# A change to a kernel

A Trainium2 kernel in raw Bass. Each change is traced through the code before it is run; then its result is given, and at the end why.

## The inputs

From the reference program:

~~~python
D_MODEL = 1024
BATCH = 1
SEQ = 512
DEPTH = 2
ATT_WIDTH = D_MODEL // 2
ATT_DIM = 64
ATT_HEADS = ATT_WIDTH // ATT_DIM
ATT_KV_HEADS = 2
KV_WIDTH = ATT_KV_HEADS * ATT_DIM
ROPE_DIM = ATT_DIM // 4
ROPE_THETA = 500000.0
CMP_BLOCK = 32
CMP_STRIDE = 16
SEL_BLOCK = 64
SEL_TOPK = 16
WINDOW = 512
Q_BLOCK = 128
FORCE_BONUS = 1.0e4
M_WIDTH = D_MODEL - ATT_WIDTH
M_HEADS = 4
M_DIM = M_WIDTH // M_HEADS
M_CHUNK = 64
M_CONV = 4
D_FF = ((8 * D_MODEL // 3 + 127) // 128) * 128
FFN_CONV = 3
RMS_EPS = 1e-6
IN_SIZES = (ATT_WIDTH, KV_WIDTH, KV_WIDTH, KV_WIDTH, KV_WIDTH, KV_WIDTH, KV_WIDTH,
            3 * ATT_HEADS, 2 * M_WIDTH, M_WIDTH, 2 * M_HEADS, M_WIDTH)
IN_COLS = sum(IN_SIZES)
kernel_name = 'hybrid_nsa_mlstm_convffn_adaln'
_drawn_inputs = setup_inputs
def setup_inputs(seed: int = 0) -> dict:
    key = jax.random.key(seed)
    ks = jax.random.split(key, 24)
    n = jax.random.normal
    L_ = DEPTH
    x = n(ks[0], (BATCH, SEQ, D_MODEL), jnp.float32)
    c = n(ks[1], (BATCH, D_MODEL), jnp.float32)
    offset = jax.random.randint(ks[2], (BATCH, 1), 0, 4096, dtype=jnp.int32)
    positions = offset + jnp.arange(SEQ, dtype=jnp.int32)[None, :]
    f_bias = jnp.linspace(3.0, 6.0, M_HEADS, dtype=jnp.float32)[None, :] + 0.1 * n(ks[3], (L_, M_HEADS))
    i_bias = 0.1 * n(ks[4], (L_, M_HEADS))
    return {
        'x': x,
        'c': c,
        'positions': positions,
        'norm1_g': 1.0 + 0.05 * n(ks[5], (L_, D_MODEL)),
        'norm2_g': 1.0 + 0.05 * n(ks[6], (L_, D_MODEL)),
        'ada_w': n(ks[7], (L_, D_MODEL, 6 * D_MODEL)) * (0.5 * D_MODEL ** -0.5),
        'ada_b': 0.02 * n(ks[8], (L_, 6 * D_MODEL)),
        'w_in': n(ks[9], (L_, D_MODEL, IN_COLS)) * D_MODEL ** -0.5,
        'cmp_pos': 0.1 * n(ks[10], (L_, 2, CMP_BLOCK, ATT_DIM)),
        'cmp_w1': n(ks[11], (L_, 2, CMP_BLOCK * ATT_DIM, ATT_DIM)) * (CMP_BLOCK * ATT_DIM) ** -0.5,
        'cmp_w2': n(ks[12], (L_, 2, ATT_DIM, ATT_DIM)) * ATT_DIM ** -0.5,
        'att_norm_g': 1.0 + 0.05 * n(ks[13], (L_, ATT_WIDTH)),
        'm_conv_w': n(ks[14], (L_, M_CONV, 2 * M_WIDTH)) * M_CONV ** -0.5,
        'm_conv_b': 0.02 * n(ks[15], (L_, 2 * M_WIDTH)),
        'm_gate_b': jnp.concatenate([i_bias, f_bias], axis=-1),
        'm_norm_g': 1.0 + 0.05 * n(ks[16], (L_, M_WIDTH)),
        'w_out': n(ks[17], (L_, D_MODEL, D_MODEL)) * D_MODEL ** -0.5,
        'ffn_up': n(ks[18], (L_, D_MODEL, 2 * D_FF)) * D_MODEL ** -0.5,
        'ffn_conv_w': n(ks[19], (L_, FFN_CONV, D_FF)) * FFN_CONV ** -0.5,
        'ffn_conv_b': 0.02 * n(ks[20], (L_, D_FF)),
        'ffn_down': n(ks[21], (L_, D_FF, D_MODEL)) * D_FF ** -0.5,
        'final_g': 1.0 + 0.05 * n(ks[22], (D_MODEL,)),
    }
def setup_inputs(seed=0):
    import zlib
    import numpy as np
    out = dict(_drawn_inputs(seed))
    spreads = {}
    factors = {'norm2_g': 2.8, 'att_norm_g': 3.295, 'm_conv_b': 8.0, 'm_norm_g': 3.756, 'ffn_conv_b': 8.0}
    for name, (base, spread) in spreads.items():
        noise = np.random.default_rng([zlib.crc32(name.encode()), seed]).standard_normal(out[name].shape)
        drawn = base * np.exp(spread * noise) if base else spread * noise
        out[name] = __import__('jax').numpy.asarray(drawn.astype(out[name].dtype))
    for name, factor in factors.items():
        out[name] = (out[name] * factor).astype(out[name].dtype)
    return out
~~~

## The kernel

This version passes the check below. Parts that the changes do not touch are left out, as marked.

~~~python
from contextlib import ExitStack
import numpy as np
import concourse.bass as bass
from concourse import mybir
dt = mybir.dt
F32, F32R, BF16 = dt.float32, dt.float32r, dt.bfloat16
ALU = mybir.AluOpType
ACT = mybir.ActivationFunctionType
AX = mybir.AxisListType
P = 128
D = 1024
T = 512
L = 2
KD = D // P
TT = T // P
F = 2816
KF = F // P
NH, DH, NG = 8, 64, 2
R = NH // NG
MH, MD = 4, 128
# ... lines 21 to 31 left out
PARS = [("ada_b", 48), ("norm1_g", KD), ("norm2_g", KD), ("m_conv_w", 4 * KD), ("cmp_pos", CB),
        ("ffn_conv_b", KF), ("m_conv_b", KD), ("ffn_conv_w", 3 * KF), ("att_norm_g", KD // 2),
        ("m_norm_g", KD // 2)]
AB, N1, N2, MW, CP, FB, MB, FW, MG = (sum(n for _, n in PARS[:i]) for i in range(9))
NPAR = sum(n for _, n in PARS)
U_QKV, U_MV, U_MO, U_MQK, U_OUT, U_UP, U_DOWN, UNITS = 0, 6, 8, 10, 14, 18, 40, 52
SLOT = 2048
RAW, HI = 3, 2
AUNITS = 24
ARING = 4
EARLY = 8
# ... lines 43 to 68 left out
def build(nc, x, c, positions, norm1_g, norm2_g, ada_w, ada_b, w_in, cmp_pos, cmp_w1, cmp_w2,
# ... lines 70 to 72 left out
    with ctx:
# ... lines 74 to 85 left out
        xT = place("xT", [P, KD, T])
# ... lines 87 to 95 left out
        w_raw = place("w_raw", [P, RAW, SLOT])
        w_lo = place("w_lo", [P, RAW, SLOT], F32R, at=raw_at)
        w_hi = place("w_hi", [P, HI, SLOT], F32R)
# ... lines 99 to 102 left out
        asum = place("asum", [P, 2, T], at=hm_at)
        craw = [sq[:], hm[:, 2, :], late_craw[:, 0, :], late_craw[:, 1, :]]
        ident = place("ident", [P, P])
# ... lines 106 to 110 left out
        eps = place("eps", [P, 1])
        ms = place("ms", [P, TT])
        root = place("root", [P, TT])
        tiny = place("tiny", [P, 1])
        par_all = place("par_all", [P, 4, P])
        par = place("par", [P, NPAR])
        cact = place("cact", [P, KD])
        mod = place("mod", [P, 48])
        am = place("am", [P, 2, KD])
# ... lines 120 to 166 left out
        asum0 = place("asum0", [P, 2, T], at=mixt_at - 8256)
        a_mqk = place("a_mqk", [P, 2, SLOT], at=mqk_at)
        a_tok = place("a_tok", [P, 2, SLOT], at=tok_at + 16384)
        a_early = a_slot + [a[:, i, :] for a in (a_mqk, a_tok) for i in range(2)]
        a_out = [a_tok[:, 0, :], a_tok[:, 1, :], a_raw[:, 0, :], a_mqk[:, 0, :], a_mqk[:, 1, :]]
        a_half = [a_raw[:, 1, i * 2 * T:(i + 1) * 2 * T] for i in range(2)]
        xtok = place("xtok", [P, TT, D], at=tok_at)
        otok = place("otok", [P, TT, D], at=mixt_at)
        prow = place("prow", [P, 4, P], at=late)
# ... lines 176 to 203 left out
        psum = ctx.enter_context(nc.psum_tensor("psum", [P, 8, T], F32))
        bank = [psum[:, i, :] for i in range(8)]
        def sem(name):
            return ctx.enter_context(nc.semaphore(name))
        s_w = [sem(f"s_w{i}") for i in range(RAW)]
        s_a = [sem(f"s_a{i}") for i in range(ARING)]
        s_e = [sem(f"s_e{i}") for i in range(EARLY)]
        s_n = [sem(f"s_n{i}") for i in range(2)]
        s_nused = sem("s_nused")
        s_asum, s_ag = sem("s_asum"), sem("s_ag")
        s_cw = sem("s_cw")
        s_x, s_par, s_pos, s_out = sem("s_x"), sem("s_par"), sem("s_pos"), sem("s_out")
# ... lines 216 to 221 stand in the diff
        s_sql, s_xh = sem("s_sql"), sem("s_xh")
        s_hm, s_hhi, s_hlo = sem("s_hm"), sem("s_hhi"), sem("s_hlo")
        s_proj = sem("s_proj")
        s_qev, s_pev, s_mvev, s_moev = (sem(n) for n in ("s_qev", "s_pev", "s_mvev", "s_moev"))
        s_vone = sem("s_vone")
        s_cv1, s_cv2, s_cv3 = sem("s_cv1"), sem("s_cv2"), sem("s_cv3")
        s_craw = sem("s_craw")
        s_rope = sem("s_rope")
        s_ift, s_ib, s_ln, s_rows, s_col, s_acol = (sem(n) for n in
                                                    ("s_ift", "s_ib", "s_ln", "s_rows", "s_col", "s_acol"))
        s_tp, s_thi, s_tev = sem("s_tp"), sem("s_thi"), sem("s_tev")
        s_hid, s_hids, s_cmp, s_cmpev = sem("s_hid"), sem("s_hids"), sem("s_cmp"), sem("s_cmpev")
        s_cS, s_csub, s_cexp, s_cT, s_cTev, s_cO, s_cev = (sem(n) for n in (
            "s_cS", "s_csub", "s_cexp", "s_cT", "s_cTev", "s_cO", "s_cev"))
        s_gat = sem("s_gat")
        s_S, s_nm, s_ST, s_exp, s_PV = (sem(n) for n in ("s_S", "s_nm", "s_ST", "s_exp", "s_PV"))
        s_nr, s_nrow = sem("s_nr"), sem("s_nrow")
        s_qm = sem("s_qm")
        s_gated, s_comb, s_asq = sem("s_gated"), sem("s_comb"), sem("s_asq")
        s_mS, s_mW, s_mWS = sem("s_mS"), sem("s_mW"), sem("s_mWS")
        s_pick, s_rc = sem("s_pick"), sem("s_rc")
        s_mO, s_mev = sem("s_mO"), sem("s_mev")
        s_rt2, s_mixa, s_mixm = sem("s_rt2"), sem("s_mixa"), sem("s_mixm")
        s_mT, s_mhi, s_mlo = sem("s_mT"), sem("s_mhi"), sem("s_mlo")
        s_xu = sem("s_xu")
        s_y1, s_y2, s_z, s_fv, s_fhi, s_flo = (sem(n) for n in (
            "s_y1", "s_y2", "s_z", "s_fv", "s_fhi", "s_flo"))
        s_fin, s_yT, s_yev = sem("s_fin"), sem("s_yT"), sem("s_yev")
# ... lines 250 to 263 left out
        def unit_used(eng, l, u):
            eng.wait_ge(s_used, l * UNITS + (u + 1 + CREDIT))
# ... lines 266 to 282 left out
        loads, where, tile_rows = [], {}, []
        for i, tile in enumerate(tiles):
            row = 0
            for name, src in tile:
                loads.append((i, row, src))
# ... lines 288 to 290 left out
            tile_rows.append(row)
        CROW, FROW = where["c"], where["final_g"]
        step_of = {name: n for name, n in PARS}
        step_of["ffn_conv_w"] = where["ffn_conv_w1"] - where["ffn_conv_w"]
        @block.sync
        def _(sp):
            for t in range(TT):
# ... lines 298 to 307 stand in the diff
                    sp.wait_ge(s_used, l * UNITS + u - RAW + 1 + CREDIT)
                for dst, src in parts:
                    sp.dma_start(dst, src).then_inc(s_w[slot_of(l, u)], 16)
            def slot(l, u, k, n):
                return w_raw[:, slot_of(l, u), 0:k * n].rearrange("p (k n) -> p k n", k=k)
            def load_rows(l, u, w, col, n):
                half = (u % 2) * 4
                src = w.rearrange("l (k p) n -> l p k n", p=P)
                for i in range(2):
                    yield (slot(l, u, 4, n)[:, 2 * i:2 * i + 2, :],
                           src[l, :, half + 2 * i:half + 2 * i + 2, col:col + n])
# ... lines 319 to 326 left out
            def load_ada(j):
                sp.wait_ge(s_aused, EARLY)
                sp.dma_start(a_slot[j % ARING].rearrange("p (k n) -> p k n", k=KD // 2), ada_rows(0, j))\
                    .then_inc(s_a[j % ARING], 16)
            def load_out(j):
# ... lines 332 to 338 left out
                else:
                    sp.wait_ge(s_aused, j - 5 + 1)
                sp.dma_start(a_out[i % 5].rearrange("p (k n) -> p k n", k=KD // 2), ada_rows(0, j))\
                    .then_inc(s_e[i], 16)
# ... lines 343 to 351 left out
            def load_w_in(l, u):
                if u < 4:
                    load(l, u, load_rows(l, u, w_in, (u // 2) * 512, 512))
                elif u < 6:
                    half = (u % 2) * 4
                    src = w_in.rearrange("l (k p) n -> l p k n", p=P)
                    dst = slot(l, u, 4, 288)
                    load(l, u, [(dst[:, :, 0:280], src[l, :, half:half + 4, 1024:1304]),
                                (dst[:, :, 280:288], src[l, :, half:half + 4, C_IF:C_IF + 8])])
# ... lines 361 to 363 left out
                    load(l, u, load_cols(l, u, w_in, C_MQK + (u - U_MQK) * 256, 0, KD))
            def load_up(l, u, j):
                src = ffn_up.rearrange("l (k p) n -> l p k n", p=P)
                dst = w_raw[:, slot_of(l, u), :].rearrange("p (k n) -> p k n", k=KD)
                load(l, u, [(dst[:, :, 0:P], src[l, :, :, j * P:(j + 1) * P]),
                            (dst[:, :, P:2 * P], src[l, :, :, F + j * P:F + (j + 1) * P])])
# ... lines 370 to 375 stand in the diff
                    sp.dma_start(w1[:, i, :, :], cmp_w1.rearrange("l i (c p) j -> l p i c j", p=P)[l, :, i])\
                        .then_inc(s_cw, 16)
                for u in range(RAW, U_OUT):
                    load_w_in(l, u)
                    if u == 11:
                        sp.wait_ge(s_aused, AIN if l == 0 else 2 * AUNITS)
                        sp.dma_start(w2[:], cmp_w2.rearrange("l i j d -> l j i d")[l]).then_inc(s_cw, 16)
                for u in range(U_OUT, U_UP):
                    if l == 0 and u == U_OUT + 3:
                        for j in range(AIN, AIN + 6):
                            load_out(j)
                    load(l, u, load_cols(l, u, w_out, (u - U_OUT) * 256, 0, KD))
                    if l == 0 and u == U_OUT + 3:
# ... lines 389 to 399 left out
                for d in range(UNITS - U_DOWN):
# ... lines 401 to 409 left out
        def _(pool):
            g = nc.gpsimd
            g.memset(ident[:], 0.0)
# ... lines 413 to 417 left out
            g.memset(eps[:], EPS)
            pool.drain()
            for m in (ident, identb):
# ... lines 421 to 428 left out
            pool.drain().then_inc(s_const, 1)
            pool.drain().then_inc(s_flo, CREDIT)
            def low(l, u):
                pool.wait_ge(s_hi, l * UNITS + u + 1)
                g.tensor_tensor(w_lo[:, slot_of(l, u), :], w_raw[:, slot_of(l, u), :],
                                w_hi[:, u % HI, :].bitcast(F32), ALU.subtract).then_inc(s_lo, 1)
            def low_part(l, u, n):
                pool.wait_ge(s_hi, l * UNITS + u + 1)
                g.tensor_tensor(w_lo[:, slot_of(l, u), 0:n], w_raw[:, slot_of(l, u), 0:n],
                                w_hi[:, u % HI, 0:n].bitcast(F32), ALU.subtract).then_inc(s_lo, 1)
            def square(first, norm, c8):
                pool.wait_ge(s_xu, first + c8 + 1)
                if c8 == 0:
                    pool.wait_ge(s_ss, norm - 1)
                    g.tensor_tensor(hm[:, 2, :], xT[:, 0, :], xT[:, 0, :], ALU.mult)
                else:
                    g.tensor_tensor(sq[:], xT[:, c8, :], xT[:, c8, :], ALU.mult)
                    pool.drain()
                    g.tensor_tensor(hm[:, 2, :], hm[:, 2, :], sq[:], ALU.add)
                if c8 == KD - 3:
# ... lines 449 to 459 stand in the diff
                for u in range(2, 15):
                    if u in (4, 5):
                        low_part(l, u, 4 * 288)
                    else:
                        low(l, u)
                unit_used(pool, l, U_OUT - 1)
# ... lines 466 to 470 left out
                for b, (t, gr) in enumerate(BLOCKS):
                    pool.wait_ge(s_gated, l * NBLK + b + 1)
                    o3 = mixt[:, t, gr * R * DH:(gr + 1) * R * DH].rearrange("p (h d) -> p h d", h=R)
                    for br in range(2):
                        g.tensor_tensor(o3, o3, t12[:, b % 2, br], ALU.add)
# ... lines 476 to 481 left out
                low(l, 15)
# ... lines 483 to 487 left out
                for q in range(4):
# ... lines 489 to 491 left out
                    if q < 3:
                        low(l, 16 + q)
                low(l, 19)
                def hidden_low(l, f):
                    pool.wait_ge(s_fhi, l * KF + f + 1)
                    g.tensor_tensor(hid_lo[:, f, :], ft[:, f % 2, :], hid_hi[:, f, :].bitcast(F32), ALU.subtract)\
# ... lines 498 to 516 left out
        def _(act):
# ... lines 518 to 520 left out
            for i, row, src in sorted(loads, key=lambda x: -x[0]):
                act.dma_start(prow[row:row + src.shape[0], i, :], src).then_inc(s_par, 16)
            def rope_tables():
# ... lines 524 to 530 left out
                act.wait_ge(s_const, 1)
                s.activation(pick[:], ident[:, 0:MH], ACT.Copy)
                act.drain()
                s.activation(pick[LOW:LOW + MH, :], ident[LOW:LOW + MH, LOW:LOW + MH], ACT.Copy)
            def last_squares(first, norm, late=None):
                act.wait_ge(s_xu, first + KD - 1)
                if late is not None:
                    act.wait_ge(s_ag, late)
                act.wait_ge(s_ss, norm - 1)
                s.activation(hm[:, 0, :], xT[:, KD - 2, :], ACT.Square).then_inc(s_sql, 1)
                for a in range(2):
                    part = slice(a * T // 2, (a + 1) * T // 2)
                    if a == 0:
                        act.wait_ge(s_xh, norm)
                    else:
                        act.wait_ge(s_xu, first + KD)
                    s.activation(hm[:, 1, part], xT[:, KD - 1, part], ACT.Square).then_inc(s_sql, 1)
            def sqrt_table():
                s.activation(tiny[:], eps[:], ACT.Sqrt)
            def high(l, u, n=SLOT):
                r = slot_of(l, u)
                act.wait_ge(s_w[r], 32 * ((l * UNITS + u) // RAW + 1))
                act.wait_ge(s_used, l * UNITS + u - 1 + CREDIT)
                s.activation(w_hi[:, u % HI, 0:n], w_raw[:, r, 0:n], ACT.Copy).then_inc(s_hi, 1)
# ... lines 555 to 558 left out
                    k0, k1 = DOWN_K[(u - U_DOWN) % 3]
                    return (k1 - k0) * 256
                return SLOT
            def norm_root(norm):
                act.wait_ge(s_ss, norm)
                s.activation(root[:], bank[7][:, 0:TT], ACT.Sqrt, bias=eps[:, 0:1], scale=1.0 / D).then_inc(s_rt, 1)
            def norm_high(chunks, shift, l, u):
# ... lines 566 to 589 stand in the diff
                if l:
                    norm_root(2 * l)
                norm_high(2 * KD * l, 0, l, 1)
                def conv_first(c8):
                    s.activation(mqk[:, c8, :], bank[c8 % 4], ACT.Identity, bias=par[:, MB + c8:MB + c8 + 1],
                                 scale=par[:, MW + 3 * KD + c8:MW + 3 * KD + c8 + 1]).then_inc(s_cv1, 1)
                def conv_silu(c8):
                    act.wait_ge(s_cv2, l * 2 * MH + c8 + 1)
                    s.activation(mqk[:, c8, :], mqk[:, c8, :], ACT.Silu).then_inc(s_cv3, 1)
                def high_of(j, scale):
                    act.wait_ge(s_tp, l * NJ + (j - J_K + 4 if j >= J_K else j + 8) + 1)
                    b = T_BANK[(j - J_K + 4 if j >= J_K else j + 8) % 4]
                    s.activation(qk[:, j, :], bank[b], ACT.Copy, scale=scale).then_inc(s_thi, 1)
                def sigmoids():
                    for t in range(TT):
                        projected(act, l, 4, t)
                        s.activation(mixt[:, t, T:D], bank[t], ACT.Sigmoid).then_inc(s_moev, 1)
                    s.activation(gat[:], gif[:, :, 0:NGATE], ACT.Sigmoid).then_inc(s_gat, 1)
                def max_rows(b):
# ... lines 609 to 612 left out
                    for h in range(R):
                        last = s.activation(low_q(b)[DH:DH + 2 * R, h, :], rows, ACT.Copy,
                                            scale=own[DH:DH + 2 * R, h:h + 1])
                    last.then_inc(s_nrow, 1)
                for u in range(U_OUT):
# ... lines 618 to 631 left out
                    if u == 1:
                        for t in range(TT):
                            projected(act, l, 0, t)
                            s.activation(tok[:, 0:NH, t, :].rearrange("p h (s d) -> p h s d", s=2),
                                         bank[t].rearrange("p (h s d) -> p h s d", h=NH, s=1)
                                         .broadcast_to([P, NH, 2, DH]), ACT.Copy).then_inc(s_qev, 1)
# ... lines 638 to 643 left out
                    if u >= U_MQK:
                        unit_used(act, l, u)
                        for c8 in (2 * (u - U_MQK), 2 * (u - U_MQK) + 1):
                            conv_first(c8)
                            if c8 >= MH:
                                s.activation(craw[c8 - MH], bank[c8 % 4], ACT.Copy).then_inc(s_craw, 1)
# ... lines 650 to 657 left out
                    if u == U_MQK + 1:
# ... lines 659 to 663 left out
                        s.activation(fe[:], fe[:], ACT.Ln, bias=ones[0:MH, 0:1]).then_inc(s_ln, 1)
# ... lines 665 to 667 left out
                for z, (b, kb) in enumerate(STEPS):
# ... lines 669 to 679 left out
                    if z == NZ - 2:
                        act.wait_ge(s_col, l + 1)
                        cols = bank[6][:, 0:2 * TT * MH].rearrange("p (i t h) -> p i t h", i=2, t=TT)
                        s.activation(acol[:, 0], cols[:, 0], ACT.Copy)
                        s.activation(acol[:, 1], cols[:, 1], ACT.Exp, scale=-1.0).then_inc(s_acol, 1)
                        act.drain()
                def mixer_high(c8):
                    act.wait_ge(s_mT, l * KD + c8 + 1)
                    s.activation(h_hi[:, c8, :], bank[c8 % 4], ACT.Copy,
                                 scale=par[:, MG + c8:MG + c8 + 1]).then_inc(s_mhi, 1)
# ... lines 690 to 695 left out
                for h in range(MH):
                    for j in range(TT):
# ... lines 698 to 702 left out
                        s.activation(mw[:, z % 3, 0:n], mix_pair(z)[1][:, 0:n], ACT.Exp,
                                     bias=acol[:, 0, j, h:h + 1]).then_inc(s_mW, 1)
                        if h == 1 and j == 1:
                            act.wait_ge(s_asq, l * NBLK + NBLK)
                            s.activation(ssq2[:, :, 0:NH], ssq[:, :, 0:NH], ACT.Sqrt, bias=eps[:, 0:1],
                                         scale=1.0 / DH).then_inc(s_rt2, 1)
# ... lines 709 to 724 left out
                def hidden_step(l, f):
                    unit_used(act, l, U_UP + f)
                    a_ps = pair(f % 3)[0]
                    s.activation(fy[:, f % 2, :], a_ps, ACT.Identity, bias=par[:, FB + f:FB + f + 1],
                                 scale=par[:, FW + 2 * KF + f:FW + 2 * KF + f + 1]).then_inc(s_y1, 1)
                    act.wait_ge(s_y2, l * KF + f + 1)
                    s.activation(fy[:, f % 2, :], fy[:, f % 2, :], ACT.Silu).then_inc(s_z, 1)
                    act.wait_ge(s_fv, l * KF + f + 1 + CREDIT)
                    s.activation(hid_hi[:, f, :], ft[:, f % 2, :], ACT.Copy).then_inc(s_fhi, 1)
# ... lines 734 to 743 left out
            for c8 in range(KD):
                act.wait_ge(s_yT, c8 + 1)
                s.activation(otok[:, :, c8 * P:(c8 + 1) * P],
                             bank[c8 % 4].rearrange("p (t n) -> p t n", t=TT), ACT.Copy).then_inc(s_yev, 1)
        @block.vector
        def _(dve):
# ... lines 750 to 763 left out
            v.tensor_scalar(angn[:], ang[:], float(1 / (2 * np.pi)), MAGIC, ALU.mult, ALU.add)
            dve.drain()
            v.tensor_scalar(angn[:], angn[:], MAGIC, None, ALU.subtract)
            for step in (C1, C2, C3):
                dve.drain()
                v.scalar_tensor_tensor(out=ang[:], in0=angn[:], scalar=-step, in1=ang[:], op0=ALU.mult, op1=ALU.add)
            dve.drain()
            v.tensor_scalar(angn[:], ang[:], float(np.pi / 2), None, ALU.add)
# ... lines 772 to 775 left out
            v.tensor_tensor(angn[:], angn[:], over[:], ALU.add)
# ... lines 777 to 779 left out
            dve.wait_ge(s_prT, 1)
            for i in range(4):
                last = v.tensor_copy(par_all[:, i, 0:tile_rows[i]], bank[7][:, i * P:i * P + tile_rows[i]])
            last.then_inc(s_pall, 1)
            dve.wait_ge(s_const, 1)
            v.tensor_reduce(out=branch[:], in_=ident[:, DH:DH + 2 * R].rearrange("p (h b) -> p b h", b=2),
                            axis=AX.X, op=ALU.add)
            v.tensor_reduce(out=own[:], in_=ident[:, DH:DH + 2 * R].rearrange("p (h b) -> p h b", b=2),
                            axis=AX.X, op=ALU.add)
            def rstd(n):
                dve.wait_ge(s_rt, n + 1)
                v.reciprocal(ms[:], root[:])
                dve.drain()
# ... lines 793 to 812 stand in the diff
                                               scalar=mod[:, shift + b:shift + b + 1],
                                               in1=h_hi[:, b, :].bitcast(F32),
                                               op0=ALU.add, op1=ALU.subtract).then_inc(s_hlo, 1)
            def x_update(l, gate, before=None):
                for q in range(4):
                    if before is not None:
# ... lines 819 to 821 left out
                    else:
                        unit_used(dve, l, U_OUT + q if gate == 16 else U_DOWN + 3 * q + 2)
                    for e in range(2):
                        c8 = 2 * q + e
                        if c8 == KD - 1:
                            unit_used(dve, l, U_OUT + 3 if gate == 16 else UNITS - 1)
                        ps = (pair((q + 2) % 3) if gate == 16 else pair((q + 1) % 3))[e]
                        for a in range(2 if c8 == KD - 1 else 1):
                            part = slice(a * T // 2, (a + 1) * T // 2) if c8 == KD - 1 else slice(0, T)
                            last = v.scalar_tensor_tensor(out=xT[:, c8, part], in0=ps[:, part],
                                                          scalar=mod[:, gate + c8:gate + c8 + 1],
                                                          in1=xT[:, c8, part], op0=ALU.mult, op1=ALU.add)
                            if c8 == KD - 1 and a == 0:
# ... lines 835 to 841 stand in the diff
                        last = v.tensor_scalar(acc, cols[:, kk, :], cact[:, k:k + 1], None, ALU.mult)
                    else:
                        last = v.scalar_tensor_tensor(out=acc if k < KD - 1 else asum0[:, j // 2 % 2, :],
                                                      in0=cols[:, kk, :], scalar=cact[:, k:k + 1], in1=acc,
                                                      op0=ALU.mult, op1=ALU.add)
                    if kk == KD // 2 - 1:
                        last.then_inc(s_aused, 1)
                    if k < KD - 1:
                        dve.drain()
                    else:
                        dve.drain().then_inc(s_asum, 1)
            def ada(unit):
                g, half = divmod(unit, 2)
                if half == 0:
                    dve.drain()
                    dve.wait_ge(s_ag, g - 1)
# ... lines 858 to 860 left out
                elif unit < AOUT:
                    dve.wait_ge(s_e[unit - AIN], 32)
# ... lines 863 to 865 left out
                cols, acc = src.rearrange("p (k n) -> p k n", k=KD // 2), bank[7]
                for kk in range(KD // 2):
                    if unit >= AOUT and kk % 2 == 0:
                        dve.wait_ge(s_n[kk // 2], 16 * (unit - AOUT + 1))
                    k = half * (KD // 2) + kk
                    if k == 0:
                        last = v.tensor_scalar(acc, cols[:, kk, :], cact[:, k:k + 1], None, ALU.mult)
                    else:
                        last = v.scalar_tensor_tensor(out=acc if k < KD - 1 else asum[:, g % 2, :], in0=cols[:, kk, :],
                                                      scalar=cact[:, k:k + 1], in1=acc, op0=ALU.mult, op1=ALU.add)
                    if unit >= AOUT and kk % 2:
                        last.then_inc(s_nused, 1)
                    if kk == KD // 2 - 1:
                        dve.drain().then_inc(s_aused, 1)
                    if k < KD - 1:
                        dve.drain()
                    else:
                        dve.drain().then_inc(s_asum, 1)
            def parameters(l):
                flat = par_all[:].rearrange("p a b -> p (a b)")
                at = 0
                for name, n in PARS:
                    at0 = l * step_of[name] + where[name]
                    v.tensor_copy(par[:, at:at + n], flat[:, at0:at0 + n])
                    at += n
                dve.drain()
            def modulation(n, c0, c1):
                dve.wait_ge(s_ag, n)
                v.tensor_tensor(mod[:, c0:c1], bank[6][:, c0:c1], par[:, AB + c0:AB + c1], ALU.add)
                dve.drain()
                if c0 < 16 <= c1:
                    v.scalar_tensor_tensor(out=am[:, 0, :], in0=mod[:, 8:16], scalar=1.0, in1=par[:, N1:N1 + KD],
                                           op0=ALU.add, op1=ALU.mult)
                if c0 < 40 <= c1:
# ... lines 900 to 920 stand in the diff
                    return v.tensor_copy(tok[:, j:j + NG, t, :].rearrange("p g (s d) -> p g s d", s=2),
                                         src.rearrange("p (g s d) -> p g s d", g=NG, s=1)
                                         .broadcast_to([P, NG, 2, DH]))
                for unit in range(EARLY, AIN) if l == 0 else ():
                    ada(unit)
                for i in range(TT, 3 * TT):
# ... lines 927 to 953 left out
                v.tensor_tensor(x1, x1, rt[:, 1], ALU.subtract)
                v.tensor_tensor(x2, x2, rt[:, 0], ALU.add)
                dve.drain().then_inc(s_rope, 1)
                if l == 0:
                    modulation(AIN // 2, 16, 24)
# ... lines 959 to 989 left out
                for h in range(NH):
                    dve.wait_ge(s_thi, l * (NJ - 4) + 4 + h + 1)
                    low = qk[DH:P, h, :]
                    v.scalar_tensor_tensor(out=low, in0=bank[T_BANK[h % 4]][DH:P, :], scalar=DH ** -0.5,
                                           in1=low.bitcast(F32), op0=ALU.mult, op1=ALU.subtract).then_inc(s_tev, 1)
# ... lines 995 to 1029 left out
                for t in range(TT):
                    v.tensor_tensor(csc[:, t], csc[:, t], cmx[:, t, :].unsqueeze(2).broadcast_to([P, NH, NCP]),
                                    ALU.subtract).then_inc(s_csub, 1)
# ... lines 1033 to 1117 left out
                def mixer_low(c8):
                    dve.wait_ge(s_mhi, l * KD + c8 + 1)
                    v.scalar_tensor_tensor(out=h_lo[:, c8, :], in0=bank[c8 % 4],
                                           scalar=par[:, MG + c8:MG + c8 + 1], in1=h_hi[:, c8, :].bitcast(F32),
                                           op0=ALU.mult, op1=ALU.subtract).then_inc(s_mlo, 1)
# ... lines 1123 to 1176 left out
                def hidden_step(l, f):
# ... lines 1178 to 1180 left out
                    v.scalar_tensor_tensor(out=y[:, 1:T], in0=a_ps[:, 0:T - 1],
                                           scalar=par[:, FW + KF + f:FW + KF + f + 1], in1=y[:, 1:T],
                                           op0=ALU.mult, op1=ALU.add)
                    dve.drain()
                    v.scalar_tensor_tensor(out=y[:, 2:T], in0=a_ps[:, 0:T - 2],
                                           scalar=par[:, FW + f:FW + f + 1], in1=y[:, 2:T],
                                           op0=ALU.mult, op1=ALU.add).then_inc(s_y2, 1)
# ... lines 1188 to 1190 left out
                for f in range(KF):
                    hidden_step(l, f)
                    if l == 0:
                        ada(AOUT + f)
                        if f == 6:
                            modulation(AUNITS // 2, 40, 48)
                def before_down(q):
                    if q == 0:
                        parameters(1)
                    if q == 2:
                        modulation(AUNITS // 2 + 10, 0, 40)
# ... lines 1202 to 1204 left out
            rstd(2 * L)
            dve.wait_ge(s_rb, 2 * L + 1)
            for c8 in range(KD):
                if c8 >= 3:
                    dve.wait_ge(s_yT, c8 - 2)
                v.scalar_tensor_tensor(out=hm[:, c8 % 3, :], in0=xT[:, c8, :],
                                       scalar=par_all[:, FROW // P, FROW % P + c8:FROW % P + c8 + 1], in1=bank[7],
                                       op0=ALU.mult, op1=ALU.mult).then_inc(s_fin, 1)
        @block.tensor
# ... lines 1214 to 1233 stand in the diff
                    pe.wait_ge(s_mod, 4 if g == AUNITS // 2 else 5)
                for i in range(4):
                    at = 4 * (g % (AUNITS // 2)) + i
                    last = m(bank[6][:, at:at + 1], src[:, g % 2, i * P:(i + 1) * P], ones[:, 0:1],
                             start=True, stop=True)
                last.then_inc(s_ag, 1)
            def sum_squares(n, parts):
                for i in parts:
                    for t in range(TT):
# ... lines 1243 to 1248 left out
                        last = m(bank[7][:, t:t + 1], hm[:, (2, 0, 1)[i], t * P:(t + 1) * P], ones[:, 0:1],
                                 start=i == 0 and t == 0, stop=i == 2, skip_group_check=True)
                if 2 in parts:
                    last.then_inc(s_ss, 1)
            def spread(n):
# ... lines 1254 to 1256 left out
                last.then_inc(s_rb, 1)
            def keep_clock(n, b):
                for _ in range(n):
                    m(bank[b].rearrange("p (a q) -> p a q", a=TT), identb[:],
                      triT[:].unsqueeze(1).broadcast_to([P, TT, P]), start=True, stop=True)
# ... lines 1262 to 1265 left out
            def tile_free(l, group, t):
# ... lines 1267 to 1270 left out
                    elif b >= 0:
                        pe.wait_ge(s_qev, l * TT + b + 1)
                elif group == 3:
                    last = max(i for i in range(3 * TT) if i % PB == t)
                    pe.wait_ge(s_pev, l * 2 * TT + last - TT + 1)
                else:
# ... lines 1277 to 1284 stand in the diff
                    for t in range(TT):
                        if k == 0:
                            tile_free(l, group, t)
                        tile = slice(t * P, (t + 1) * P)
                        b = (group * TT + t) % PB if group < 3 else t
                        ps, hi = bank[b][:, 0:n], w_hi[:, u % HI, kk * n:(kk + 1) * n]
                        m(ps, h_hi[:, k, tile], hi, start=k == 0, stop=False)
                        m(ps, h_hi[:, k, tile], w_lo[:, slot_of(l, u), kk * n:(kk + 1) * n], start=False, stop=False)
# ... lines 1293 to 1296 left out
                    for t in range(TT if u < 2 else 0):
                        if t == 0:
                            pe.wait_ge(s_hlo, l * 2 * KD + k + 1)
                        last = m(bank[t][:, 0:n], h_lo[:, k, t * P:(t + 1) * P],
                                 w_hi[:, u % HI, kk * n:(kk + 1) * n], start=False, stop=k == KD - 1)
# ... lines 1302 to 1307 left out
            def column_unit(u, banks, nk, rhs, first, last, ready=None, between=None):
                for kk in range(nk):
                    if ready is not None:
                        ready(kk)
                    for e in range(2):
                        at = kk * 256 + e * P
                        hi, lo = rhs(kk)
                        ins = three(banks[e], w_hi[:, u % HI, at:at + P], w_lo[:, slot_of(l, u), at:at + P], hi, lo,
# ... lines 1316 to 1320 left out
            def last_unit(u, banks, nk, rhs, first, n, spare):
                for e in range(2):
                    for kk in range(nk):
# ... lines 1324 to 1329 left out
                        ins = three(banks[e], w_hi[:, u % HI, at:at + P], w_lo[:, slot_of(l, u), at:at + P], hi, lo,
                                    first and kk == 0, kk == nk - 1)
                    ins.then_inc(s_used if e else s_half, 1)
                pe.wait_ge(s_xu, KD * n + 6)
                keep_clock(4, spare)
                sum_squares(n, (2,))
                keep_clock(3, spare)
                spread(n)
                if n < 2 * L:
# ... lines 1339 to 1365 stand in the diff
                def transpose_chunk(n):
                    j = (J_X + n, J_K + n - 4, n - 8, n - 8)[n // 4]
                    if n == 0:
                        pe.wait_ge(s_rope, l + 1)
                    elif n in (1, 2):
                        pe.wait_ge(s_ib, l + 1)
                    elif n == 3:
                        pe.wait_ge(s_mod, 2 if l == 0 else 6)
                    else:
                        pe.wait_ge(s_tev, l * NJ + n - 3)
                    for t in range(TT):
                        last = nc.tensor.transpose(bank[T_BANK[n % 4]][:, t * P:(t + 1) * P], tok[:, j, t, :],
                                                   ident[:])
                    last.then_inc(s_tp, 1)
                def gate_rows():
                    pe.wait_ge(s_pev, l * 2 * TT + 2 * TT)
                    for i, b in enumerate((5, 7)):
                        for t in range(TT):
                            last = nc.tensor.transpose(bank[b][0:MH, t * P:(t + 1) * P],
                                                       gif[:, t, NGATE + i * MH:NGATE + (i + 1) * MH], ident[:])
# ... lines 1386 to 1496 left out
                for i in range(4):
                    u = U_MQK + i
                    pe.wait_ge(s_lo, l * UNITS + u + 1)
# ... lines 1500 to 1600 left out
                for q in range(4):
                    u = U_OUT + q
                    pe.wait_ge(s_lo, l * UNITS + u + 1)
                    if q == 3:
                        pe.wait_ge(s_xu, KD + 2 * KD * l + 2)
# ... lines 1606 to 1614 left out
                def up(l, f):
                    pe.wait_ge(s_lo, l * UNITS + U_UP + f + 1)
# ... lines 1617 to 1641 left out
                for d in range(UNITS - U_DOWN):
# ... lines 1643 to 1646 left out
                    pe.wait_ge(s_lo, l * UNITS + u + 1)
                    if d % 3 == 0:
                        if q < 3:
                            pe.wait_ge(s_fv, l * KF + 20 + q + CREDIT)
                        else:
                            pe.wait_ge(s_xu, 2 * KD + 2 * KD * l + 2)
# ... lines 1653 to 1685 left out
~~~

## The check

Each version is built for the chip and then run in the instruction-level simulator with its race detector on. The run must end, and the outputs must be finite and agree with the reference within bounds. A version can fail by a data race, a semaphore race, a deadlock, NaN or inf, wrong values, a read of memory that it has not written, or a refusal by the build. The simulator fills memory that was never written with NaN and refuses most reads of bytes that still belong to an earlier tile.

## Change 1, to the kernel above

~~~diff
--- before.py
+++ after.py
@@ -216,6 +216,7 @@
         s_const, s_ang, s_sin = sem("s_const"), sem("s_ang"), sem("s_sin")
         s_prT, s_pall, s_cact, s_xT = sem("s_prT"), sem("s_pall"), sem("s_cact"), sem("s_xT")
         s_hi, s_lo, s_used = sem("s_hi"), sem("s_lo"), sem("s_used")
+        s_lq = sem("s_lq")
         s_half = sem("s_half")
         s_aused, s_mod = sem("s_aused"), sem("s_mod")
         s_sqa, s_ss, s_rt, s_dg, s_rb = (sem(n) for n in ("s_sqa", "s_ss", "s_rt", "s_dg", "s_rb"))
@@ -298,10 +299,12 @@
                 sp.dma_start(xtok[:, t, :], x[0, t * P:(t + 1) * P, :]).then_inc(s_x, 16)
             sp.dma_start(gate_b[:], m_gate_b.rearrange("l (t h) -> h l t", t=2),
                          allow_slow_non_contiguous=True).then_inc(s_pos, 16)
-            for i in (2, 3, 0, 1, 4, 5, 6, 7):
+            def load_early(i):
                 sp.dma_start(a_early[i].rearrange("p (k n) -> p k n", k=KD // 2),
                              ada_w.rearrange("l (k p) n -> l p k n", p=P)
                              [0, :, i % 2 * 4:i % 2 * 4 + 4, i // 2 * T:(i // 2 + 1) * T]).then_inc(s_e[i], 16)
+            for i in (0, 1, 4, 5, 2, 3):
+                load_early(i)
             def load(l, u, parts):
                 parts = list(parts)
                 if l * UNITS + u >= RAW:
@@ -370,6 +373,8 @@
             for l in range(L):
                 for u in range(RAW):
                     load_w_in(l, u)
+                    for i in (6, 7) if l == 0 and u == 0 else ():
+                        load_early(i)
                 for j in range(EARLY, AIN) if l == 0 else ():
                     load_ada(j)
                 for i in range(2):
@@ -449,11 +454,18 @@
                     pool.drain().then_inc(s_sqa, 1)
                 else:
                     pool.drain()
-            low(0, 0)
+            pool.wait_ge(s_hi, 1)
+            for i in range(4):
+                at = slice(i * T, (i + 1) * T)
+                g.tensor_tensor(w_lo[:, 0, at], w_raw[:, 0, at], w_hi[:, 0, at].bitcast(F32), ALU.subtract)\
+                    .then_inc(s_lq, 1)
+            pool.drain().then_inc(s_lo, 1)
             for l in range(L):
                 if l:
                     pool.wait_ge(s_ss, 2 * l)
                 low(l, 1)
+                if l == 0:
+                    pool.wait_ge(s_ag, EARLY // 2)
                 g.memset(v_sw[:, :, :, :, DH:DH + 1], 1.0)
                 g.memset(v_m[:, :, :, MD:MD + 1], 1.0)
                 pool.drain().then_inc(s_vone, 1)
@@ -566,24 +578,25 @@
                 if chunks:
                     high(l, u)
                 for c8 in range(KD):
-                    if c8 == 3 and not chunks:
+                    if c8 == KD // 2 and not chunks:
                         high(l, u)
                     act.wait_ge(s_hm, chunks + c8 + 1)
                     s.activation(h_hi[:, c8, :], bank[4 + c8 % 2], ACT.Identity,
                                  bias=mod[:, shift + c8:shift + c8 + 1]).then_inc(s_hhi, 1)
             act.wait_ge(s_const, 1)
+            s.activation(tiny[:], eps[:], ACT.Silu)
             act.wait_ge(s_x, 16 * TT)
             for t in range(TT):
                 s.activation(hm[:, 0:2, :].rearrange("p a b -> p (a b)"), xtok[:, t, :], ACT.Square,
                              accum_out=ms[:, t:t + 1])
                 act.drain()
-            s.activation(root[:], ms[:], ACT.Sqrt, bias=eps[:, 0:1], scale=1.0 / D).then_inc(s_rt, 1)
             act.wait_ge(s_pall, 1)
             s.activation(cact[:], par_all[:].rearrange("p a b -> p (a b)")[:, CROW:CROW + KD], ACT.Silu)\
                 .then_inc(s_cact, 1)
+            s.activation(root[:], ms[:], ACT.Sqrt, bias=eps[:, 0:1], scale=1.0 / D).then_inc(s_rt, 1)
             for c8 in range(KD):
                 act.wait_ge(s_xT, c8 + 1)
-                s.activation(xT[:, c8, :], bank[c8 % 6], ACT.Copy).then_inc(s_xu, 1)
+                s.activation(xT[:, c8, :], bank[c8 % 4], ACT.Copy).then_inc(s_xu, 1)
             rope_tables()
             high(0, 0)
             for l in range(L):
@@ -793,20 +806,19 @@
                 for t in range(TT):
                     v.tensor_scalar(diag[:, t, :], ident[:], ms[:, t:t + 1], None, ALU.mult).then_inc(s_dg, 1)
             def norm(l, n, chunks, which):
-                if n:
-                    rstd(n)
-                else:
-                    dve.wait_ge(s_xu, KD)
+                rstd(n)
                 dve.wait_ge(s_rb, n + 1)
+                norm_chunks(chunks, which, 0, KD)
+            def norm_chunks(chunks, which, c0, c1):
                 shift = (0, 24)[which]
-                for c8 in range(KD + 1):
-                    if c8 < KD:
+                for c8 in range(c0, c1 + 1):
+                    if c8 < c1:
                         if c8 >= 2:
                             dve.wait_ge(s_hlo, chunks + c8 - 1)
                         v.scalar_tensor_tensor(out=bank[4 + c8 % 2], in0=xT[:, c8, :],
                                                scalar=am[:, which, c8:c8 + 1], in1=bank[7],
                                                op0=ALU.mult, op1=ALU.mult).then_inc(s_hm, 1)
-                    if c8 >= 1:
+                    if c8 > c0:
                         b = c8 - 1
                         dve.wait_ge(s_hhi, chunks + b + 1)
                         v.scalar_tensor_tensor(out=h_lo[:, b, :], in0=bank[4 + b % 2],
@@ -835,7 +847,7 @@
                                 last.then_inc(s_xh, 1)
                         last.then_inc(s_xu, 1)
             def early(j):
-                cols, acc = a_early[j].rearrange("p (k n) -> p k n", k=KD // 2), bank[2]
+                cols, acc = a_early[j].rearrange("p (k n) -> p k n", k=KD // 2), bank[5]
                 for kk in range(KD // 2):
                     k = j % 2 * (KD // 2) + kk
                     if k == 0:
@@ -900,21 +912,33 @@
                     v.scalar_tensor_tensor(out=am[:, 1, :], in0=mod[:, 32:40], scalar=1.0, in1=par[:, N2:N2 + KD],
                                            op0=ALU.add, op1=ALU.mult)
                 dve.drain().then_inc(s_mod, 1)
-            rstd(0)
+            dve.drain()
+            parameters(0)
             dve.wait_ge(s_cact, 1)
-            for j in range(2, EARLY):
-                if j == EARLY - 1:
-                    dve.wait_ge(s_ag, EARLY // 2 - 2)
-                dve.wait_ge(s_e[j], 16)
-                if j == 6:
-                    parameters(0)
-                if j == 2:
-                    dve.wait_ge(s_xu, 3)
-                early(j)
+            for half in range(2):
+                c0, c1 = half * KD // 2, (half + 1) * KD // 2
+                for j in (4, 5) if half == 0 else (6, 7):
+                    dve.wait_ge(s_e[j], 16)
+                    early(j)
+                    if j == 4:
+                        rstd(0)
+                dve.wait_ge(s_ag, 2 * half + 2)
+                v.tensor_tensor(mod[:, c0:c1], bank[6][:, c0:c1], par[:, AB + c0:AB + c1], ALU.add)
+                v.tensor_tensor(mod[:, KD + c0:KD + c1], bank[6][:, KD + c0:KD + c1],
+                                par[:, AB + KD + c0:AB + KD + c1], ALU.add)
+                dve.drain()
+                v.scalar_tensor_tensor(out=am[:, 0, c0:c1], in0=mod[:, KD + c0:KD + c1], scalar=1.0,
+                                       in1=par[:, N1 + c0:N1 + c1], op0=ALU.add, op1=ALU.mult)
+                dve.drain()
+                if half == 0:
+                    dve.wait_ge(s_xu, KD)
+                    dve.wait_ge(s_rb, 1)
+                else:
+                    dve.drain().then_inc(s_mod, 1)
+                norm_chunks(0, 0, c0, c1)
             for l in range(L):
-                if l == 0:
-                    modulation(EARLY // 2, 0, 16)
-                norm(l, 2 * l, 2 * KD * l, 0)
+                if l:
+                    norm(l, 2 * l, 2 * KD * l, 0)
                 if l == 1:
                     modulation(AUNITS, 40, 48)
                 def doubled(j, t, src):
@@ -1214,20 +1238,6 @@
         def _(pe):
             m = nc.tensor.matmul
             pe.drain().then_inc(s_used, CREDIT)
-            pe.wait_ge(s_const, 1)
-            pe.wait_ge(s_par, 16 * len(loads))
-            for i in range(4):
-                n = tile_rows[i]
-                last = nc.tensor.transpose(bank[7][:, i * P:i * P + n], prow[0:n, i, :], ident[0:n, 0:n])
-            last.then_inc(s_prT, 1)
-            pe.wait_ge(s_x, 16 * TT)
-            for c8 in range(KD):
-                if c8 >= 6:
-                    pe.wait_ge(s_xu, c8 - 5)
-                for t in range(TT):
-                    last = nc.tensor.transpose(bank[c8 % 6][:, t * P:(t + 1) * P],
-                                               xtok[:, t, c8 * P:(c8 + 1) * P], ident[:])
-                last.then_inc(s_xT, 1)
             def ada_sums(g, src=asum):
                 pe.wait_ge(s_asum, g + 1)
                 if g in (AUNITS // 2, AUNITS - 2):
@@ -1277,8 +1287,11 @@
                     pe.wait_ge(s_mvev, l * TT + t + 1)
             def token_unit(l, u, n, between=None):
                 group = u // 2
-                pe.wait_ge(s_lo, l * UNITS + u + 1)
+                if l or u:
+                    pe.wait_ge(s_lo, l * UNITS + u + 1)
                 for kk in range(4):
+                    if not (l or u):
+                        pe.wait_ge(s_lq, kk + 1)
                     k = (u % 2) * 4 + kk
                     if u < 2:
                         pe.wait_ge(s_hhi, l * 2 * KD + k + 1)
@@ -1339,27 +1352,52 @@
                     keep_clock(6, spare)
             def h_of(k):
                 return h_hi[:, k, :], h_lo[:, k, :]
+            def turn_x(c8):
+                if c8 >= 4:
+                    pe.wait_ge(s_xu, c8 - 3)
+                for t in range(TT):
+                    last = nc.tensor.transpose(bank[c8 % 4][:, t * P:(t + 1) * P],
+                                               xtok[:, t, c8 * P:(c8 + 1) * P], ident[:])
+                last.then_inc(s_xT, 1)
+            def ada_products(g):
+                for half in range(2):
+                    pe.wait_ge(s_e[2 * g + half], 16)
+                    for i in range(4):
+                        for kk in range(KD // 2):
+                            kc = half * (KD // 2) + kk
+                            at = kk * T + i * P
+                            last = m(bank[6][:, 4 * g + i:4 * g + i + 1], a_early[2 * g + half][:, at:at + P],
+                                     cact[:, kc:kc + 1], start=(kc == 0 and i == 0), stop=(kc == KD - 1),
+                                     skip_group_check=True)
+                last.then_inc(s_ag, 1)
+                pe.drain().then_inc(s_aused, 2)
+            pe.wait_ge(s_const, 1)
+            keep_clock(16, 4)
+            pe.wait_ge(s_x, 16 * TT)
+            for c8 in range(4):
+                turn_x(c8)
+            keep_clock(4, 4)
+            pe.wait_ge(s_par, 16 * len(loads))
+            for i in range(4):
+                n = tile_rows[i]
+                last = nc.tensor.transpose(bank[7][:, i * P:i * P + n], prow[0:n, i, :], ident[0:n, 0:n])
+            last.then_inc(s_prT, 1)
+            keep_clock(6, 4)
+            pe.wait_ge(s_cact, 1)
+            ada_products(0)
+            pe.drain().then_inc(s_asum, 2)
+            for c8 in range(4, KD):
+                turn_x(c8)
             spread(0)
-            pe.wait_ge(s_cact, 1)
-            for i in range(4):
-                for k in range(KD):
-                    if i == 0 and k % 4 == 0:
-                        pe.wait_ge(s_e[k // 4], 16)
-                    at = k % 4 * T + i * P
-                    last = m(bank[6][:, i:i + 1], a_early[k // 4][:, at:at + P], cact[:, k:k + 1],
-                             start=(k == 0), stop=(k == KD - 1))
-            last.then_inc(s_ag, 1)
-            pe.drain().then_inc(s_aused, 2)
-            pe.drain().then_inc(s_asum, 1)
-            for g in range(1, EARLY // 2):
-                ada_sums(g, asum0)
+            ada_sums(2, asum0)
+            ada_products(1)
             for l in range(L):
-                ada_at_step = {(1, 3): 4, (2, 1): 5, (U_OUT + 1, 1): 6, (U_OUT + 1, 6): 7, (U_OUT + 2, 3): 8,
+                ada_at_step = {(0, 2): 3, (1, 3): 4, (2, 1): 5, (U_OUT + 1, 1): 6, (U_OUT + 1, 6): 7, (U_OUT + 2, 3): 8,
                                (U_OUT + 2, 7): 9} if l == 0 else {}
                 def beside_ada(u):
                     def between(kk):
                         if (u, kk) in ada_at_step:
-                            ada_sums(ada_at_step[u, kk])
+                            ada_sums(ada_at_step[u, kk], asum0 if u == 0 else asum)
                     return between
                 for u in range(U_MV):
                     token_unit(l, u, 512 if u < 4 else 288, beside_ada(u))
~~~

### Trace

1. Hunks in order.
 - New semaphore `s_lq`.
 - sync: the early ada loads become 0,1,4,5,2,3, then 6,7 after unit 0 of layer 0.
 - pool: `low(0,0)` becomes four quarters with `s_lq`, then a drain raising `s_lo`; a wait `s_ag >= 4` before the `v_sw` and `v_m` memsets.
 - act: `high` moves to c8 == 4; a Silu on `tiny` is added; the root Sqrt moves after `cact`; the xT copy reads `bank[c8 % 4]`.
 - vector: `norm` is split into `norm_chunks`; `early` accumulates in bank 5; the prologue is rewritten in two halves.
 - tensor: transposes move, `ada_products(0)` and `(1)` are new, `token_unit` waits on `s_lq`, and `(0,2): 3` is added.

2. Early loads. `s_e[i]` gets 16 per early load; `load_out` adds 16 later, which the waits on 32 match. Loads 6 and 7 come after unit 0. `load_ada` waits `s_aused >= 8`. The increments are `ada_products` 2+2 and `early(4..7)` 1 each, since kk == 3 raises `s_aused` once per call. The sum is 8, which equals EARLY, and all eight are required, so the order among them does not matter.

3. Later `s_aused` counts such as `j - 5 + 1` rest on 8 early ones plus DVE ada units in order, and the total is unchanged.

4. `s_asum`. `ada_sums(g)` waits `s_asum >= g + 1`. PE adds 2 after `ada_products(0)`; DVE adds 1 after `early(5)` and 1 after `early(7)`. `ada_sums(2)` waits 3: PE's 2 precede in its own program, so 3 requires `early(5)`. If `early(5)` finishes first the value is 1, then 3. `ada_sums(3)` waits 4: all. Could different increments meet the wait of 3? DVE reaches `early(7)` only after `s_ag >= 2`, which needs `ada_sums(2)`. So the first DVE increment is the one met. Two engines increment one semaphore, but the PE's own drain is program-ordered before its wait.

5. `s_ag`. `ada_products(0)` gives 1, `ada_sums(2)` 2, `ada_products(1)` 3, `ada_sums(3)` 4. DVE half 0 waits 2: columns 0:4 (g 0) and 8:12 (g 2), with KD = 8, c0 = 0, c1 = 4. Half 1 waits 4: columns 4:8 (g 1) and 12:16 (g 3). `load_ada` groups then use g = 4 and 5. In `ada(8)`, half == 0 waits `s_ag >= 3`. These totals agree.

6. Deadlock question: `ada_sums(3)` runs inside `between` at (0,2) of the first token unit. That unit at kk = 0..2 needs `s_hhi` 1..3, produced in half 0 of `norm_chunks` (chunks 0..3). DVE half 1 needs `early(6)`, `early(7)`, then `s_ag >= 4`, given at (0,2). After kk = 3, k = 3 `s_hhi >= 4` is in half 0. The PE also uses `h_lo[k]` with `s_hlo >= k+1` at u = 0: all in half 0. No cycle there. Pool waits `s_ag >= 4` after `low(0,1)`; `low(0,1)` needs `s_hi >= 2`, which `high(0,1)` raises at c8 == 4 on ACT, before the wait on `s_hm >= 5`. `high(0,1)` waits `s_w[1]` and `s_used >= 0 - ...+CREDIT`: u - 1 = 0, met by CREDIT. No cycle.

7. `s_lq` quarters. Pool raises `s_lq` per quarter; PE waits kk + 1. Column span kk*512 matches n = 512. Does `low(0,1)` follow? `s_lo` 1 comes after the drain. Unit 0 skips the `s_lo` wait; later waits of u + 1 are served by in-order pool completions. `w_hi` is covered too: pool waited for `s_hi >= 1`, so `s_lq >= 1` orders it for PE. Quarter reuse of `w_raw` slot 0 by unit 3 waits `s_used`, after all four quarters were consumed.

8. Banks. Token unit 0 writes banks `(group*TT+t) % PB` = 0..3. The xT transposes use 0..3; ACT copies them under `s_xu`. The first matmul into bank 0 follows `s_hhi`, after all ACT xT copies in ACT order. `early` uses bank 5: `early(4)` and `(5)` run before norm half 0. In half 0 `norm_chunks` writes banks 4 and 5 for c8 0..3; ACT reads them under `s_hm` and `s_hhi`. `early(6)` writes bank 5 in half 1: the last users are ACT reading c8 3 (`s_hhi >= 4` was waited) and DVE's own `h_lo` read at b = 3. That DVE read and the DVE write at `early(6)` have only a wait on `s_e[6]` between them.

9. Same-engine ordering: bank 5 is read by the `h_lo` instruction for b = 3, then overwritten by `early(6)`'s first `tensor_scalar`. That is write-after-read on a strict-FIFO engine, where the Trainium skill's VectorE page says only read-after-write is unsafe. In half 1, chunk c8 = 4 waits `s_hlo >= 3`; c8 = 5 waits `s_hlo >= 4`. Bank 5 by `early(7)`: acc is last read at k = 7, then `norm_chunks` c8 = 5 writes bank 5; drains lie between.

10. Bank 4: `keep_clock(.., 4)` writes it on PE in the prologue. It is written after `s_const` only, while `identb` and `triT` must be ready; `s_const` follows pool's drain. DVE writes bank 4 after `s_rb >= 1`, later in PE order than every `keep_clock`. The matmul start=True writes have no reader.

11. Bank 7: DVE reads it for `par_all` under `s_prT`; then `spread(0)` writes bank 7. Its lines are left out except `s_dg` waits, which follow `rstd(0)` on DVE after the copies. `spread(0)` on PE needs `diag` after `early(4)` on DVE: `rstd(0)` waits `s_rt >= 1`, raised by ACT after `cact`. `early(4)` needs `s_e[4]` only. ACT's xT copies need `s_xT`, of which c8 0..3 come before `s_prT`, and 4..7 wait `s_xu` 1..4. No cycle. `rstd(0)` between `early(4)` and `early(5)` leaves bank 5 untouched.

12. Bank 6: `ada_products(g)` uses start only at kc = 0, i = 0, so that clears all `has_written` bits of bank 6 on all quadrants, while data stay. For i = 1..3 the first product finds clear bits and overwrites. Column order is half outer: half 1 accumulates each. In `ada_products(1)`, columns 4..7: start at column 4 clears the bits of 0..3 and 8..11, whose data remain. `ada_sums(2)` ran complete before. Good. DVE reads bank 6 in half 0 after `s_ag >= 2`: columns 0:4 and 8:12. PE proceeds at once to `ada_products(1)`, which writes bank 6 columns 4..7, without waiting for DVE; it waits only `s_e[2]` and `s_e[3]`, which are DMA counts.

13. Can that pair be simultaneous? DVE's `mod[:, c0:c1]` read of `bank[6][:, 0:4]` and `bank[6][:, 8:12]` begin on `s_ag >= 2`. PE's matmuls into bank 6 begin after `ada_sums(2)` if `s_e[2]`, `s_e[3]` are already 16. No semaphore from DVE precedes them. The Trainium skill's PSUM page says a PE write and a VectorE access to one bank and quadrant collide even at disjoint columns. The guard that `ada_sums` has, `s_mod` at g 12 and 22, exists for exactly this hazard. Here there is none.

14. Half 1 is similar in shape: DVE reads after `s_ag >= 4`; the next PE write to bank 6 is `ada_sums(4)` at (1,3), which waits `s_asum >= 5`, raised by DVE's `ada(9)` after those reads. That one is ordered. The same reasoning protected the old code, where `modulation` waited for all early groups.

15. `asum0[:, j // 2 % 2]`: j = 5 gives 0, j = 7 gives 1; `ada_sums` reads g % 2 = 0 and 1. `s_mod`: one increment from half 1, as before. Removed `s_xu` wait on `early`: bank 2 is no longer used. `cact` overwrites nothing.

16. Weighing: most counts close. The exposed place is bank 6, where `ada_products(1)` writes with only DMA waits while DVE reads columns 0:4 and 8:12. Race detection on ordering finds it whatever the timing if it works by bank. The forecast is a PSUM bank race.

Verdict before the run: it fails with a data race (chance of passing: 22 in 100).

### Result

The version failed with a data race.

~~~text
PsumBankConflict: PSUM bank conflict (core 0): DVE READ(psum) and the earlier PE WRITE(psum) both use PSUM bank 6, partitions 0-31, and nothing orders them: the earlier instruction is PE instruction #112 and engine DVE is only synchronized with PE instructions through #102.
Prior Instruction I-4832 :  PE Matmult out=[dt.float32@psum_set+3078:[[4096, 128], [1, 1]]] in=[dt.float32@cact_76_set+1:[[8, 128], [1, 1]], dt.float32@a_mix_95_set+768:[[4096, 128], [1, 128]]] start_tensor_calc=False stop_tensor_calc=False tile_size=(128, 128) tile_position=(0, 0) 
Current Instruction I-2663 : DVE TensorTensor wait:S[s_ag]>=2 out=[dt.float32@mod_77_set:[[48, 128], [1, 4]]] in=[dt.float32@psum_set+3072:[[4096, 128], [1, 4]], dt.float32@par_75_set:[[232, 128], [1, 4]]] op=AluOpType.add 
~~~

## Trying a fix

Step 13 found this: DVE's `s_ag >= 2` add reads bank 6 at 3072, while PE #112 writes 3078, column 6 of `ada_products(1)`. DVE knows PE only through #102. PE needs a release after the reads; step 9's bank 5 reuse gets a drain.

~~~diff
--- before.py
+++ after.py
@@ -217,5 +217,5 @@
         s_prT, s_pall, s_cact, s_xT = sem("s_prT"), sem("s_pall"), sem("s_cact"), sem("s_xT")
         s_hi, s_lo, s_used = sem("s_hi"), sem("s_lo"), sem("s_used")
-        s_lq = sem("s_lq")
+        s_lq, s_m6 = sem("s_lq"), sem("s_m6")
         s_half = sem("s_half")
         s_aused, s_mod = sem("s_aused"), sem("s_mod")
@@ -918,4 +918,5 @@
             for half in range(2):
                 c0, c1 = half * KD // 2, (half + 1) * KD // 2
+                dve.drain()
                 for j in (4, 5) if half == 0 else (6, 7):
                     dve.wait_ge(s_e[j], 16)
@@ -927,5 +928,5 @@
                 v.tensor_tensor(mod[:, KD + c0:KD + c1], bank[6][:, KD + c0:KD + c1],
                                 par[:, AB + KD + c0:AB + KD + c1], ALU.add)
-                dve.drain()
+                dve.drain().then_inc(s_m6, 1)
                 v.scalar_tensor_tensor(out=am[:, 0, c0:c1], in0=mod[:, KD + c0:KD + c1], scalar=1.0,
                                        in1=par[:, N1 + c0:N1 + c1], op0=ALU.add, op1=ALU.mult)
@@ -1391,4 +1392,5 @@
             spread(0)
             ada_sums(2, asum0)
+            pe.wait_ge(s_m6, 1)
             ada_products(1)
             for l in range(L):
~~~

The drain that raises `s_m6` follows both bank 6 reads, so `ada_products(1)` starts after them. No cycle appears: `spread(0)` and `ada_sums(2)` precede the new wait, and DVE needs only those to reach it. The second increment follows the first on DVE. The added drain precedes `early(6)`, which rewrites bank 5. One semaphore is added. The remaining risk is a hidden fault in left-out placements, such as what overlaps `asum0`. Chance of passing: 77 in 100.

The patched version passed the check.

The pass confirms that a release by DVE before `ada_products(1)` closes the bank 6 fault; the patched version was not run on a chip. It is a cure, giving up PE's overlap with the half 0 reads. The added `dve.drain()` was not tested alone; in half 0 it repeats the drain ending `parameters(0)`. "DVE needs only those" is false: DVE also waits on `s_cact`, `s_e[4]`, `s_e[5]` and `s_rt`. In the printed lines none of these depends on `ada_products(1)`, so no cycle follows.

## Why change 1 failed

The rule, from the message and the Trainium skill's PSUM page, is that accesses of two engines to one bank and quadrant must be ordered, even at disjoint columns. Before the change, `modulation(EARLY // 2, 0, 16)` read bank 6 only at `s_ag` 4, after all the early groups. On a chip the page measures `PSUM_COLLISION` and wrong read data for a VectorE read against a PE write.

The trace in hindsight. The forecast was right, and by the true cause. Steps 12 and 13 decided it.

Step 9 is false where it says the VectorE page says "only read-after-write is unsafe". That page says the DRAIN does not make a same-engine read-after-write safe, and it also warns of Vector instructions that can hang with no wait between them. A warning about read-after-write does not by itself close the bank 5 overwrite by `early(6)`. The patched version places a drain there, and since no run tested that drain alone, its need stays open.

Step 11 is false where it says that the lines of `spread` are left out "except `s_dg` waits": the only printed line of its body is `last.then_inc(s_rb, 1)`, and no wait on `s_dg` is printed. Its order for bank 7 does not rest on left-out lines: DVE raises `s_pall` after the copies, ACT waits for it before it raises `s_cact`, and PE waits `s_cact` before `spread(0)`. Step 11 is also false where it says that `early(4)` needs `s_e[4]` only: it reads `cact`, and `dve.wait_ge(s_cact, 1)` stands before it. Step 13 is too broad where it says that no semaphore from DVE precedes the matmuls: `ada_sums(2)` waits for the `s_asum` increment after `early(5)`, but DVE raises that before the reads, so the hazard stands. The first result settles that the checker works by bank and partitions, the doubt left in step 16.

To carry over. When one engine reads part of a PSUM bank and another engine then writes that bank in a quadrant they share, at whatever columns, find the semaphore, direct or through other engines, by which the reader releases the write. Disjoint columns do not supply it, nor does a DMA count unless that DMA was itself issued behind a wait or an explicit drain that covers the reads.
